# A change to a kernel

A Trainium2 kernel in Tile. Each change is traced through the code before it is run; then its result is given, and at the end why.

## The inputs

From the reference program:

~~~python
D_MODEL = 1024
BATCH = 1
SEQ = 2048
DEPTH = 2
N_A_LAYERS = DEPTH // 2
N_B_LAYERS = DEPTH - N_A_LAYERS
GLA_HEADS = 4
GLA_KEY_DIM = D_MODEL // 2
GLA_VAL_DIM = D_MODEL
GLA_HEAD_K = GLA_KEY_DIM // GLA_HEADS
GLA_HEAD_V = GLA_VAL_DIM // GLA_HEADS
GLA_GATE_RANK = 16
GLA_GATE_NORMALIZER = 16.0
GLA_CHUNK = 64
GLA_SPLITS = [GLA_KEY_DIM, 2 * GLA_KEY_DIM, 2 * GLA_KEY_DIM + GLA_VAL_DIM, 2 * GLA_KEY_DIM + 2 * GLA_VAL_DIM]
GLA_IN_DIM = 2 * GLA_KEY_DIM + 2 * GLA_VAL_DIM + GLA_GATE_RANK
SB_HEADS = 16
SB_HEAD_DIM = D_MODEL // SB_HEADS
SB_WIDTH = SB_HEADS * SB_HEAD_DIM
SB_QBLOCK = 128
RMS_EPS = 1e-6
kernel_name = 'yoco_gla_stickbreaking_adaln'
_first_inputs = setup_inputs
_narrow_inputs = setup_inputs
~~~

The reference program's inputs, by name, type and shape:

~~~text
x: float32 [1, 2048, 1024]
c: float32 [1, 1024]
norm_gain: float32 [2, 1024]
w_ada: float32 [2, 1024, 3072]
b_ada: float32 [2, 3072]
gla_w_in: float32 [1, 1024, 3088]
gla_w_gk2: float32 [1, 16, 512]
gla_b_gk: float32 [1, 512]
gla_o_gain: float32 [1, 256]
gla_w_out: float32 [1, 1024, 1024]
kv_gain: float32 [1024]
kv_w_ada: float32 [1024, 2048]
kv_b_ada: float32 [2048]
w_kv: float32 [1024, 2048]
sb_w_in: float32 [1, 1024, 2048]
sb_w_out: float32 [1, 1024, 1024]
final_gain: float32 [1024]
~~~

## The kernel

This version passes the check below.

~~~python
from contextlib import ExitStack
import numpy as np
import concourse.bass as bass
import concourse.tile as tile
from concourse import mybir
from concourse._compat import with_exitstack
F32 = mybir.dt.float32
F32R = mybir.dt.float32r
AF = mybir.ActivationFunctionType
ALU = mybir.AluOpType
PSUM = bass.MemoryType.PSUM
DRAM = bass.MemoryType.DRAM
P = 128
D = 1024
KT = D // P
SEQ = 2048
TG = 512
NG = SEQ // TG
GH = 4
GV = 256
SBP = 8
EPS = 1e-6
VECS = (("c", 8), ("b_ada", 48), ("norm_gain", 16), ("kv_b_ada", 16), ("kv_gain", 8),
        ("final_gain", 8), ("b_gk", 4), ("o_gain", 2))
GN = 16.0
QS = 128.0 ** -0.5
SCALE_B = 64.0 ** -0.5
@with_exitstack
def yoco_kernel(ctx: ExitStack, tc: tile.TileContext, I: dict, O: dict):
    nc = tc.nc
    cpool = ctx.enter_context(tc.tile_pool(name="cpool", bufs=1))
    act = ctx.enter_context(tc.tile_pool(name="act", bufs=12))
    wraw = ctx.enter_context(tc.tile_pool(name="wraw", bufs=3))
    wsp = ctx.enter_context(tc.tile_pool(name="wsp", bufs=10))
    m4 = ctx.enter_context(tc.tile_pool(name="m4", bufs=14))
    m2 = ctx.enter_context(tc.tile_pool(name="m2", bufs=22))
    pl = ctx.enter_context(tc.tile_pool(name="pl", bufs=4, space=PSUM))
    pz = ctx.enter_context(tc.tile_pool(name="pz", bufs=2, space=PSUM))
    pw = ctx.enter_context(tc.tile_pool(name="pw", bufs=2, space=PSUM))
    po = pl
    dram = ctx.enter_context(tc.tile_pool(name="dram", bufs=1, space=DRAM))
    def t2(name, dt=F32):
        return m2.tile([P, TG], dt, tag="m2", name=name)
    def t4(name, shape, dt=F32):
        return m4.tile(shape, dt, tag="m4", name=name)
    def tact(name):
        return act.tile([P, 2, TG], F32R, tag="act", name=name)
    def bank(pool, name):
        return pool.tile([P, 512], F32, tag=pool.name, name=name)
    ctx.enter_context(tc.manual_schedule(engines={mybir.EngineType.PE}))
    ident = cpool.tile([P, P], F32, tag="ident", name="ident")
    nc.gpsimd.memset(ident, 1.0)
    nc.gpsimd.affine_select(ident, ident, pattern=[[-1, P]], compare_op=ALU.is_equal,
                            fill=0.0, base=0, channel_multiplier=1)
    mean_d = cpool.tile([P, P], F32, tag="mean_d", name="mean_d")
    nc.vector.memset(mean_d, 1.0 / D)
    mean_v = cpool.tile([P, P], F32, tag="mean_v", name="mean_v")
    nc.vector.memset(mean_v, 1.0 / GV)
    ones = cpool.tile([P, 1], F32, tag="ones", name="ones")
    nc.vector.memset(ones, 1.0)
    epsc = cpool.tile([P, 1], F32, tag="epsc", name="epsc")
    nc.vector.memset(epsc, EPS)
    vecs = cpool.tile([P, sum(n for _, n in VECS)], F32, tag="vecs", name="vecs")
    nc.sync.dma_start(vecs, I["vecs"])
    off, V = 0, {}
    for name, n in VECS:
        V[name] = vecs[:, off:off + n]
        off += n
    c_col, b_ada, norm_gain = V["c"], V["b_ada"], V["norm_gain"]
    kv_b_ada, kv_gain, final_gain = V["kv_b_ada"], V["kv_gain"], V["final_gain"]
    b_gk, o_gain = V["b_gk"], V["o_gain"]
    s_col = cpool.tile([P, KT], F32, tag="s_col", name="s_col")
    nc.scalar.activation(s_col, c_col, AF.Sigmoid)
    nc.vector.tensor_tensor(s_col, s_col, c_col, op=ALU.mult)
    mods = {}
    def load_half(name, src, hf):
        raw = wraw.tile([P, 4, 256], F32, tag="wraw", name=f"wr_{name}_{hf}")
        nc.sync.dma_start(raw, src[:, 4 * hf:4 * hf + 4, :])
        hi = wsp.tile([P, 4, 256], F32R, tag="wsp", name=f"wh_{name}_{hf}")
        lo = wsp.tile([P, 4, 256], F32R, tag="wsp", name=f"wl_{name}_{hf}")
        return raw, hi, lo
    def load_split(name, src):
        out = []
        for hf in range(2):
            raw, hi, lo = load_half(name, src, hf)
            nc.scalar.activation(hi, raw, AF.Copy)
            nc.vector.tensor_tensor(lo, raw, hi.bitcast(F32), op=ALU.subtract)
            out += [(hi[:, j], lo[:, j]) for j in range(4)]
        return out
    def load_scaled(name, src, out, mod, acc):
        a, b = mod
        for hf in range(2):
            raw, hi, lo = load_half(name, src, hf)
            out += [(hi[:, j], lo[:, j]) for j in range(4)]
            for j in range(4):
                kt = 4 * hf + j
                s = a[:, kt:kt + 1]
                nc.scalar.activation(hi[:, j], raw[:, j], AF.Copy, scale=s)
                nc.vector.scalar_tensor_tensor(lo[:, j], raw[:, j], s, hi[:, j].bitcast(F32),
                                               op0=ALU.mult, op1=ALU.subtract)
                s = b[:, kt:kt + 1]
                if kt == 0:
                    nc.vector.tensor_scalar(acc, raw[:, j], s, None, op0=ALU.mult)
                else:
                    nc.vector.scalar_tensor_tensor(acc, raw[:, j], s, acc, op0=ALU.mult, op1=ALU.add)
                yield
    def mm3(out, w, blk, x, order=range(KT), first=True, last=True):
        end = len(order) - 1
        for i, kt in enumerate(order):
            hi, lo = w[kt]
            hi = hi[:, blk * P:(blk + 1) * P]
            lo = lo[:, blk * P:(blk + 1) * P]
            nc.tensor.matmul(out, hi, x[kt][0], start=first and i == 0, stop=False)
            nc.tensor.matmul(out, hi, x[kt][1], start=False, stop=False)
            nc.tensor.matmul(out, lo, x[kt][0], start=False, stop=last and i == end)
            yield
    def urgent():
        return tc.high_priority(offset=1000)
    def result(gen):
        while True:
            try:
                next(gen)
            except StopIteration as e:
                return e.value
    def run(gen):
        for _ in gen:
            pass
    def chain(*gens):
        for x in gens:
            yield from x
    def weave(main, *sides):
        for i, _ in enumerate(main):
            for gen, start, every in sides:
                if i >= start and (i - start) % every == 0:
                    next(gen, None)
    def sumsq_steps(name, xs):
        acc = t2(f"ss_{name}")
        for i, x in enumerate(xs):
            if i == 0:
                nc.scalar.activation(acc, x, AF.Square)
            else:
                s = t2(f"sq_{name}_{i}")
                nc.scalar.activation(s, x, AF.Square)
                nc.vector.tensor_tensor(acc, acc, s, op=ALU.add)
            yield
        return acc
    def rstd(name, sq, mean):
        ms = bank(po, f"ms_{name}")
        sq = sq if isinstance(sq, list) else [sq]
        for i, x in enumerate(sq):
            nc.tensor.matmul(ms, mean, x, start=i == 0, stop=i == len(sq) - 1)
        r = t2(f"r_{name}")
        q = t2(f"rq_{name}")
        nc.scalar.activation(r, ms, AF.Ln, bias=epsc)
        nc.scalar.activation(r, r, AF.Exp, scale=-0.5)
        nc.scalar.activation(q, r, AF.Square)
        nc.vector.scalar_tensor_tensor(q, ms, epsc, q, op0=ALU.add, op1=ALU.mult)
        nc.vector.tensor_scalar(q, q, -0.5, 1.5, op0=ALU.mult, op1=ALU.add)
        nc.vector.tensor_tensor(r, r, q, op=ALU.mult)
        return r
    def split(hi, lo, src):
        nc.scalar.activation(hi, src, AF.Copy)
        nc.vector.tensor_tensor(lo, src, hi.bitcast(F32), op=ALU.subtract)
        return hi, lo
    def ada_rows(name, w, j, pool):
        acc = t4(f"aa_{name}_{j}", [P, D])
        for kt in range(KT):
            raw = pool.tile([P, D], F32, tag=pool.name, name=f"wa_{name}_{j}_{kt}")
            nc.sync.dma_start(raw, w[kt * P:(kt + 1) * P, j * D:(j + 1) * D])
            s = s_col[:, kt:kt + 1]
            if kt == 0:
                nc.vector.tensor_scalar(acc, raw, s, None, op0=ALU.mult)
            else:
                nc.vector.scalar_tensor_tensor(acc, raw, s, acc, op0=ALU.mult, op1=ALU.add)
            yield
        return acc
    def ada_sum(pc, acc):
        for f in range(8):
            nc.tensor.matmul(pc[:, f:f + 1], acc[:, f * P:(f + 1) * P], ones, start=True, stop=True)
    def new_cond(name, n):
        mods[name] = cpool.tile([P, 8 * n], F32, tag=f"cond_{name}", name=f"cond_{name}")
        return mods[name]
    def ada(name, w, b, j0, n):
        cond = new_cond(name, n)
        for j in range(n):
            acc = yield from ada_rows(name, w, j0 + j, wraw)
            for _ in range(3):
                yield
            pc = bank(po, f"pc_{name}_{j}")
            ada_sum(pc, acc)
            nc.vector.tensor_tensor(cond[:, 8 * j:8 * j + 8], pc[:, 0:8],
                                    b[:, 8 * (j0 + j):8 * (j0 + j) + 8], op=ALU.add)
            yield
    def modulation(name, gain, cond):
        a = cpool.tile([P, KT], F32, tag=f"a_{name}", name=f"a_{name}")
        nc.vector.scalar_tensor_tensor(a, cond[:, 8:16], 1.0, gain, op0=ALU.add, op1=ALU.mult)
        return a, cond[:, 0:8]
    x1_d = [dram.tile([P, KT, TG], F32, tag=f"x1_{g}", name=f"x1_{g}") for g in range(NG)]
    xn_d = [dram.tile([P, KT, 2, TG], F32, tag=f"xn_{g}", name=f"xn_{g}") for g in range(NG)]
    og_d = [dram.tile([P, SBP, TG], F32, tag=f"og_{g}", name=f"og_{g}") for g in range(NG)]
    def load_x(g, i, name="x"):
        t = t4(f"{name}_{g}_{i}", [P, 2, TG])
        nc.sync.dma_start(t, I["x"][g][:, 2 * i:2 * i + 2, :])
        return [t[:, 0], t[:, 1]]
    def normed_in(T):
        r = rstd(f"x{T.g}", T.ss, mean_d)
        yield
        yield
        for i in range(4):
            xs = load_x(T.g, i, "xx")
            for j in range(2):
                modulate(T, 2 * i + j, xs[j], r)
                yield
    def modulate(T, kt, src, r):
        a, b = mods["l0m"]
        a, b = a[:, kt:kt + 1], b[:, kt:kt + 1]
        name = f"h_{T.g}_{kt}"
        h = tact(name) if kt < 4 else t4(name, [P, 2, TG], F32R)
        xn = t2(f"xn_{T.g}_{kt}")
        if r is not None:
            nc.vector.tensor_tensor(xn, src, r, op=ALU.mult)
            src = xn
        if r is None and kt % 2:
            nc.vector.tensor_scalar(xn, src, a, b, op0=ALU.mult, op1=ALU.add)
        else:
            nc.scalar.activation(xn, src, AF.Identity, bias=b, scale=a)
        T.hs.append(split(h[:, 0], h[:, 1], xn))
    def start():
        T = start_group(0)
        xs = sum((load_x(0, i) for i in range(4)), [])
        sq = []
        for kt in range(KT):
            sq.append(t2(f"sq_x0_{kt}"))
            nc.scalar.activation(sq[kt], xs[kt], AF.Square)
        r = rstd("x0", sq, mean_d)
        for kt in range(KT):
            eng = nc.gpsimd if kt % 2 else nc.vector
            eng.tensor_tensor(xs[kt], xs[kt], r, op=ALU.mult)
        w = I["w_ada"][0]
        accs = [None, None]
        accs[0] = yield from ada_rows("l0", w, 0, act)
        cond = new_cond("l0", 2)
        pc = bank(po, "pc_l0")
        rows = ada_rows("l0", w, 1, act)
        for _ in range(4):
            next(rows)
        ada_sum(pc[:, 0:8], accs[0])
        accs[1] = yield from rows
        ada_sum(pc[:, 8:16], accs[1])
        with urgent():
            nc.vector.tensor_tensor(cond, pc[:, 0:16], b_ada[:, 0:16], op=ALU.add)
            mods["l0m"] = modulation("l0", norm_gain[:, 0:8], cond)
        gate_weights()
        ahead.append(next(blocks))
        for kt in range(KT):
            modulate(T, kt, xs[kt], None)
        return T
    masks = cpool.tile([P, 2, TG], mybir.dt.bfloat16, tag="masks", name="masks")
    nc.gpsimd.memset(masks, 1.0)
    nc.gpsimd.memset(masks[:, 0].rearrange("p (c t) -> p c t", t=64)[:, :, 0:1], 0.0)
    nc.gpsimd.memset(masks[:, 1].rearrange("p (c t) -> p c t", t=128)[:, :, 0:1], 0.0)
    states = [t4(f"state{i}", [P, GH, GV]) for i in range(2)]
    nc.gpsimd.memset(states[0], 0.0)
    lrw = cpool.tile([P, KT, 32], F32R, tag="lrw", name="lrw")
    gk2 = cpool.tile([32, 512], F32, tag="gk2", name="gk2")
    def gate_weights():
        raw = m2.tile([P, KT, 16], F32, tag="m2", name="lrw_raw")
        nc.sync.dma_start(raw, I["w_lr"])
        nc.scalar.activation(lrw[:, :, 0:16], raw, AF.Copy)
        nc.vector.tensor_tensor(lrw[:, :, 16:32], raw, lrw[:, :, 0:16].bitcast(F32), op=ALU.subtract)
        nc.sync.dma_start(gk2[0:16], I["w_gk2"])
        nc.sync.dma_start(gk2[16:32], I["w_gk2"])
    def gate_low_rank(T):
        pr = bank(po, f"plr_{T.g}")
        for kt in range(KT):
            nc.tensor.matmul(pr[0:32], lrw[:, kt], T.hs[kt][0], start=kt == 0, stop=False)
            nc.tensor.matmul(pr[0:32], lrw[:, kt], T.hs[kt][1], start=False, stop=kt == KT - 1)
        T.lr = t2(f"lr_{T.g}")
        with urgent():
            nc.vector.tensor_copy(T.lr[0:32], pr[0:32])
    def gate(T, h):
        n = f"{T.g}_{h}"
        u = bank(po, f"u_{n}")
        nc.tensor.matmul(u, gk2[:, h * P:(h + 1) * P], T.lr[0:32], start=True, stop=True)
        bg = b_gk[:, h:h + 1]
        gk = t2(f"gk_{n}")
        e = t2(f"e_{n}")
        nc.vector.tensor_scalar(gk, u, bg, 0.0, op0=ALU.add, op1=ALU.min)
        nc.scalar.activation(e, u, AF.Abs, bias=bg)
        nc.scalar.activation(e, e, AF.Exp, scale=-1.0)
        nc.scalar.activation(e, e, AF.Ln, bias=1.0)
        nc.vector.tensor_tensor(gk, gk, e, op=ALU.subtract)
        b64 = e
        b128 = t2(f"b128_{n}")
        b64c = b64.rearrange("p (c t) -> p c t", t=64)
        b128c = b128.rearrange("p (c t) -> p c t", t=128)
        nc.vector.tensor_tensor_scan(b64, masks[:, 0], gk, 0.0, ALU.mult, ALU.add)
        nc.vector.tensor_tensor_scan(b128, masks[:, 1], gk, 0.0, ALU.mult, ALU.add)
        bl = m2.tile([P, 8], F32, tag="bl", name=f"bl_{n}", bufs=2)
        nc.vector.tensor_scalar(bl[:, 0:4], b128c[:, :, 127], 1.0 / GN, None, op0=ALU.mult)
        nc.vector.tensor_scalar(bl[:, 4:8], b64c[:, 0::2, 63], 1.0 / GN, None, op0=ALU.mult)
        G = Piece()
        G.ke, G.kf, G.kn, G.qe, G.qf = gk, t2(f"kf_{n}"), t2(f"kn_{n}"), b64, b128
        nc.scalar.activation(G.ke, b64, AF.Exp, scale=-1.0 / GN)
        for s in range(4):
            nc.scalar.activation(G.kf[:, s * P:(s + 1) * P], b128[:, s * P:(s + 1) * P], AF.Exp,
                                 bias=bl[:, s:s + 1], scale=-1.0 / GN)
            nc.scalar.activation(G.kn[:, s * 64:(s + 1) * 64], b64c[:, 2 * s, :], AF.Exp,
                                 bias=bl[:, 4 + s:5 + s], scale=-1.0 / GN)
        nc.scalar.activation(G.qe, b64, AF.Exp, scale=1.0 / GN)
        nc.scalar.activation(G.qf, b128, AF.Exp, scale=1.0 / GN)
        G.dec = m2.tile([P, 4], F32, tag="dec", name=f"dec_{n}", bufs=3)
        nc.scalar.activation(G.dec, bl[:, 0:4], AF.Exp)
        T.G[h] = G
    def qkv(T, h):
        n = f"{T.g}_{h}"
        wv = next_weight()
        v = t4(f"v_{n}", [P, 4, GV])
        for half in range(2):
            pv = bank(pl, f"pv_{n}_{half}")
            for s in range(2):
                tb = 2 * half + s
                o = pv[:, s * GV:(s + 1) * GV]
                for kt in range(KT):
                    hi, lo = wv[kt]
                    xh = T.hs[kt][0][:, tb * P:(tb + 1) * P]
                    xl = T.hs[kt][1][:, tb * P:(tb + 1) * P]
                    nc.tensor.matmul(o, xh, hi, start=kt == 0, stop=False)
                    nc.tensor.matmul(o, xh, lo, start=False, stop=False)
                    nc.tensor.matmul(o, xl, hi, start=False, stop=kt == KT - 1)
                    if kt % 2:
                        yield
            with urgent():
                nc.scalar.activation(v[:, 2 * half:2 * half + 2], pv, AF.Copy)
        wkq = next_weight()
        G = T.G[h]
        G.v = v
        pk = bank(pl, f"pk_{n}")
        yield from mm3(pk, wkq, 0, T.hs)
        with urgent():
            nc.vector.tensor_tensor(G.ke, pk, G.ke, op=ALU.mult)
            kn = G.kn[:, 0:256].rearrange("p (c t) -> p c t", t=64)
            nc.vector.tensor_tensor(kn, pk.rearrange("p (c t) -> p c t", t=64)[:, 0::2, :], kn, op=ALU.mult)
            nc.vector.tensor_tensor(G.kf, pk, G.kf, op=ALU.mult)
        pq = bank(pl, f"pq_{n}")
        yield from mm3(pq, wkq, 1, T.hs)
        with urgent():
            nc.vector.scalar_tensor_tensor(G.qe, pq, QS, G.qe, op0=ALU.mult, op1=ALU.mult)
            nc.vector.scalar_tensor_tensor(G.qf, pq, QS, G.qf, op0=ALU.mult, op1=ALU.mult)
    def gla(T, h):
        n = f"{T.g}_{h}"
        G = T.G.pop(h)
        psc = bank(pw, f"psc_{n}")
        for s in range(4):
            c0 = s * P
            nc.tensor.matmul(psc[:, c0:c0 + P], G.ke[:, c0:c0 + P], G.qe[:, c0:c0 + P], start=True, stop=True)
            nc.tensor.matmul(psc[0:64, c0 + 64:c0 + P], G.kn[:, s * 64:(s + 1) * 64],
                             G.qe[:, c0 + 64:c0 + P], start=True, stop=True)
            yield
        sc = t2(f"sc_{n}")
        with urgent():
            nc.scalar.activation(sc, psc, AF.Copy)
        sc3 = sc.rearrange("p (c t) -> p c t", t=P)
        nc.gpsimd.affine_select(sc3, sc3, pattern=[[0, 4], [1, P]], compare_op=ALU.is_ge,
                                fill=0.0, base=0, channel_multiplier=-1)
        pkt = bank(pw, f"pkt_{n}")
        for s in range(4):
            nc.tensor.transpose(pkt[:, s * P:(s + 1) * P], G.kf[:, s * P:(s + 1) * P], ident)
        kft = t2(f"kft_{n}")
        with urgent():
            nc.vector.tensor_copy(kft, pkt)
        for _ in range(T.gap):
            yield
        pos = [bank(pz, f"po_{n}_{v2}") for v2 in range(2)]
        old, new = states[T.g % 2][:, h], states[(T.g + 1) % 2][:, h]
        part = t4(f"st_{n}", [P, 3, GV])
        st = [old] + [part[:, i] for i in range(3)] + [new]
        for s in range(4):
            cols = slice(s * P, (s + 1) * P)
            for v2 in range(2):
                nc.tensor.matmul(pos[v2][:, cols], G.v[:, s, v2 * P:(v2 + 1) * P], sc[:, cols],
                                 start=s == 0, stop=False)
            if s % 2 == 0:
                pst = bank(pw, f"pst_{n}_{s}")
            inc = pst[:, (s % 2) * GV:(s % 2 + 1) * GV]
            nc.tensor.matmul(inc, kft[:, cols], G.v[:, s], start=True, stop=True)
            with urgent():
                nc.vector.scalar_tensor_tensor(st[s + 1], st[s], G.dec[:, s:s + 1], inc,
                                               op0=ALU.mult, op1=ALU.add)
            yield
        for _ in range(T.gap - 2):
            yield
        for s in range(4):
            cols = slice(s * P, (s + 1) * P)
            for v2 in range(2):
                nc.tensor.matmul(pos[v2][:, cols], st[s][:, v2 * P:(v2 + 1) * P], G.qf[:, cols],
                                 start=False, stop=s == 3)
            yield
        with urgent():
            ss = result(sumsq_steps(f"o{n}", pos))
        for _ in range(T.gap - 2):
            yield
        r = rstd(f"o{n}", ss, mean_v)
        on = t4(f"on_{n}", [P, 2, TG])
        for v2 in range(2):
            nc.vector.scalar_tensor_tensor(on[:, v2], pos[v2], o_gain[:, v2:v2 + 1], r,
                                           op0=ALU.mult, op1=ALU.mult)
        T.on[h] = on
        yield
    def out_gate(T, h):
        n = f"{T.g}_{h}"
        wg = next_weight()
        for v2 in range(2):
            pg = bank(pl, f"pg_{n}_{v2}")
            yield from mm3(pg, wg, v2, T.hs)
            sg = t2(f"sg_{n}_{v2}")
            nc.scalar.activation(sg, pg, AF.Sigmoid)
            nc.vector.tensor_tensor(sg, pg, sg, op=ALU.mult)
            T.sg[h, v2] = sg
    def gated(T, h):
        on = T.on.pop(h)
        for v2 in range(2):
            sg = T.sg.pop((h, v2))
            nc.vector.tensor_tensor(sg, on[:, v2], sg, op=ALU.mult)
            og = tact(f"og_{T.g}_{h}_{v2}")
            T.og.append(split(og[:, 0], og[:, 1], sg))
    def out_proj(T):
        g = T.g
        gt = mods["g0"]
        T.x1 = []
        for fp in range(4):
            w = next_weight()
            x1 = t4(f"x1_{g}_{fp}", [P, 2, TG])
            nc.sync.dma_start(x1, I["x"][g][:, 2 * fp:2 * fp + 2, :])
            py = [bank(pl, f"py_{g}_{2 * fp + j}") for j in range(2)]
            for hf in range(2) if fp == 0 else ():
                for j in range(2):
                    yield from mm3(py[j], w, j, T.og, range(4 * hf, 4 * hf + 4), hf == 0, hf == 1)
            for j in range(2):
                f = 2 * fp + j
                if fp:
                    yield from mm3(py[j], w, j, T.og)
                nc.vector.scalar_tensor_tensor(x1[:, j], py[j], gt[:, f:f + 1], x1[:, j],
                                               op0=ALU.mult, op1=ALU.add)
                T.x1.append(x1[:, j])
            nc.sync.dma_start(x1_d[g][:, 2 * fp:2 * fp + 2, :], x1)
    def normed_out(T):
        g = T.g
        ss = yield from sumsq_steps(f"y{g}", T.x1)
        for _ in range(10):
            yield
        r = rstd(f"y{g}", ss, mean_d)
        for f in range(KT):
            nc.vector.tensor_tensor(T.x1[f], T.x1[f], r, op=ALU.mult)
            xn = tact(f"x1n_{g}_{f}")
            split(xn[:, 0], xn[:, 1], T.x1[f])
            nc.sync.dma_start(xn_d[g][:, f], xn.bitcast(F32))
            yield
    class Piece:
        pass
    def start_group(g):
        T = Piece()
        T.g, T.hs, T.G, T.on, T.sg, T.og = g, [], {}, {}, {}, []
        T.gap = 8
        return T
    def squares_in(T):
        T.ss = yield from sumsq_steps(f"x{T.g}", (x for i in range(4) for x in load_x(T.g, i)))
    def call(f, *a):
        f(*a)
        yield
    def weight_blocks():
        for g in range(NG):
            seq = [("v", 0), ("kq", 0), ("v", 1), ("kq", 1), ("v", 2), ("kq", 2), ("g", 0),
                   ("v", 3), ("kq", 3), ("g", 1), ("g", 2), ("g", 3)] + [("out0", i) for i in range(4)]
            for kind, i in seq:
                yield load_split(f"{kind}{g}_{i}", I["w_" + kind][i])
    blocks = weight_blocks()
    ahead = []
    def next_weight():
        if not ahead:
            ahead.append(next(blocks))
        w = ahead.pop()
        n = next(blocks, None)
        if n is not None:
            ahead.append(n)
        return w
    sides = []
    def spawn(gen, delay=0, every=1):
        sides.append([gen, delay, every])
        return gen
    def play(main):
        for _ in main:
            for f in list(sides):
                if f[1] > 0:
                    f[1] -= 1
                else:
                    f[1] = f[2] - 1
                    try:
                        next(f[0])
                    except StopIteration:
                        sides.remove(f)
    def heads(T):
        for h in range(GH):
            while T.ready <= h:
                yield
            yield from gla(T, h)
    def gates(T):
        for h in range(GH):
            while h not in T.on or (h, 1) not in T.sg:
                yield
            gated(T, h)
            yield
    def is_ready(T):
        T.ready += 1
        yield
    def layer0():
        T = result(start())
        after = iter(())
        slow = ada("g0", I["w_ada"][0], b_ada, 2, 1)
        for g in range(NG):
            gate_low_rank(T)
            T.ready = 0
            spawn(slow, 3, 8)
            spawn(call(gate, T, 0), 1)
            spawn(after, 6, 2)
            mix, gat = spawn(heads(T)), spawn(gates(T))
            N = start_group(g + 1) if g + 1 < NG else None
            for h, g_h in ((0, ()), (1, ()), (2, (0,)), (3, (1, 2, 3))):
                if h + 1 < GH:
                    spawn(call(gate, T, h + 1), 20)
                yield from qkv(T, h)
                spawn(is_ready(T), 5)
                for i in g_h:
                    if i == 2 and N:
                        spawn(squares_in(N), 2, 2)
                    yield from out_gate(T, i)
            run(mix)
            run(gat)
            into = normed_in(N) if N else prepare_pair(0)
            spawn(into, 4, 5 if N else 4)
            yield from out_proj(T)
            run(into)
            run(slow)
            after = normed_out(T)
            if g == 0:
                slow = ada("kv", I["kv_w_ada"], kv_b_ada, 0, 2)
            if g == 1:
                mods["kvm"] = modulation("kv", kv_gain, mods["kv"])
                slow = ada("l1", I["w_ada"][1], b_ada[:, 24:48], 0, 3)
            if g == 2:
                mods["l1m"] = modulation("l1", norm_gain[:, 8:16], mods["l1"])
                mods["g1"] = mods["l1"][:, 16:24]
            T = N
        last.append(after)
    A, B = slice(0, 64), slice(64, 128)
    def new_weights(p):
        W = Piece()
        W.acc = t2(f"wacc_{p}").rearrange("p (i f) -> p i f", i=2)
        W.w, W.bias = {}, [None, None]
        return W
    def pair_weights(p, W, i):
        which, m = (("w_kv", "kvm"), ("w_qg", "l1m"))[i]
        W.w[which] = []
        return load_scaled(f"{which}{p}", I[which][p], W.w[which], mods[m], W.acc[:, i])
    def pair_bias(p, W, i):
        if W.bias[i] is None:
            pb = bank(pl, f"pb_{p}_{i}")
            W.bias[i] = m2.tile([P, 2], F32, tag="wbias", name=f"wbias_{p}_{i}", bufs=4)
            for j in range(2):
                nc.tensor.matmul(pb[:, j:j + 1], W.acc[:, i, j * P:(j + 1) * P], ones,
                                 start=True, stop=True)
            nc.vector.tensor_copy(W.bias[i], pb[:, 0:2])
        return W.bias[i][:, 0:1], W.bias[i][:, 1:2]
    LIN_STEPS = 4 * KT + 1
    def pair_linear(p, g, W, Ls):
        L = Piece()
        prev = Ls[g - 1] if g else None
        Ls.append(L)
        xs = []
        for kt in range(KT):
            x = tact(f"xb_{p}_{g}_{kt}")
            nc.sync.dma_start(x.bitcast(F32), xn_d[g][:, kt])
            xs.append((x[:, 0], x[:, 1]))
        n = f"{p}_{g}"
        pv = bank(pl, f"lv_{n}")
        yield from mm3(pv, W.w["w_kv"], 1, xs)
        bk, bv = pair_bias(p, W, 0)
        vt = t2(f"vt_{n}")
        nc.scalar.activation(vt, pv, AF.Identity, bias=bv)
        L.last = m2.tile([P, 1], F32, tag="vlast", name=f"vl_{n}", bufs=2)
        nc.gpsimd.tensor_copy(L.last, vt[:, TG - 1:TG])
        dv = t2(f"dv_{n}")
        nc.vector.tensor_tensor(dv[:, 1:], vt[:, 1:], vt[:, 0:TG - 1], op=ALU.subtract)
        if prev is None:
            nc.gpsimd.tensor_copy(dv[:, 0:1], vt[:, 0:1])
        else:
            nc.gpsimd.tensor_tensor(dv[:, 0:1], vt[:, 0:1], prev.last, op=ALU.subtract)
        pk = bank(pl, f"lk_{n}")
        yield from mm3(pk, W.w["w_kv"], 0, xs)
        L.k = t4(f"k_{n}", [P, 2, TG], F32R)
        nc.scalar.activation(L.k[A, 0], pk[A], AF.Identity, bias=bk[A])
        nc.scalar.activation(L.k[B, 1], pk[B], AF.Identity, bias=bk[B])
        nc.vector.scalar_tensor_tensor(L.k[B, 0], pk[A], bk[A], L.k[A, 0].bitcast(F32),
                                       op0=ALU.add, op1=ALU.subtract)
        nc.vector.scalar_tensor_tensor(L.k[A, 1], pk[B], bk[B], L.k[B, 1].bitcast(F32),
                                       op0=ALU.add, op1=ALU.subtract)
        pq = bank(pl, f"lq_{n}")
        yield from mm3(pq, W.w["w_qg"], 0, xs)
        bq, bgt = pair_bias(p, W, 1)
        L.q = t4(f"q_{n}", [P, 2, TG], F32R)
        L.ql = t2(f"ql_{n}", F32R)
        nc.scalar.activation(L.q[A, 0], pq[A], AF.Identity, bias=bq[A])
        nc.scalar.activation(L.q[B, 1], pq[B], AF.Identity, bias=bq[B])
        nc.gpsimd.dma_start(L.q[B, 0].bitcast(F32), L.q[A, 0].bitcast(F32))
        nc.gpsimd.dma_start(L.q[A, 1].bitcast(F32), L.q[B, 1].bitcast(F32))
        nc.vector.scalar_tensor_tensor(L.ql[A], pq[A], bq[A], L.q[A, 0].bitcast(F32),
                                       op0=ALU.add, op1=ALU.subtract)
        nc.vector.scalar_tensor_tensor(L.ql[B], pq[B], bq[B], L.q[B, 1].bitcast(F32),
                                       op0=ALU.add, op1=ALU.subtract)
        pg = bank(pl, f"lg_{n}")
        for i, _ in enumerate(mm3(pg, W.w["w_qg"], 1, xs)):
            yield
            if i == 5:
                pd = bank(pl, f"pd_{n}")
                for s in range(4):
                    nc.tensor.transpose(pd[:, s * P:(s + 1) * P], dv[:, s * P:(s + 1) * P], ident)
                L.v = t4(f"v2_{n}", [P, 4, 2, 2, 64], F32R)
                pd4 = pd.rearrange("p (s h d) -> p s h d", s=4, h=2)
                nc.scalar.activation(L.v[:, :, :, 0], pd4, AF.Copy)
                nc.vector.tensor_tensor(L.v[:, :, :, 1], pd4, L.v[:, :, :, 0].bitcast(F32), op=ALU.subtract)
        L.g = t2(f"g_{n}")
        nc.scalar.activation(L.g, pg, AF.Sigmoid, bias=bgt)
        nc.vector.scalar_tensor_tensor(L.g, pg, bgt, L.g, op0=ALU.add, op1=ALU.mult)
    class Unit:
        def __init__(self, p, g, h, c, Ls, before):
            self.p, self.g, self.h, self.c = p, g, h, c
            self.Ls, self.before = Ls, before
            self.diag = c == g
            self.n = f"{p}_{g}_{h}_{c}"
            self.S, self.split = [], []
        def scores(self, tb):
            L, h, diag = self.Ls[self.g], self.h, self.diag
            k = self.Ls[self.c].k
            mine = slice(64 * h, 64 * h + 64)
            w = (tb + 1) * P if diag else TG
            tcol = slice(tb * P, (tb + 1) * P)
            z = bank(pz, f"z_{self.n}_{tb}")[:, 0:w]
            nc.tensor.matmul(z, L.q[:, h, tcol], k[:, h, 0:w], start=True, stop=False)
            nc.tensor.matmul(z, L.ql[mine, tcol], k[mine, h, 0:w], start=False, stop=True)
            s_ = t2(f"S_{self.n}_{tb}")
            s = s_[:, 0:w]
            nc.scalar.activation(s, z, AF.Sigmoid, scale=SCALE_B)
            nc.scalar.activation(z, z, AF.Sigmoid, scale=-SCALE_B)
            if diag:
                nc.gpsimd.affine_select(s[:, w - P:], s[:, w - P:], pattern=[[-1, P]],
                                        compare_op=ALU.is_gt, fill=0.0, base=0, channel_multiplier=1)
            nc.vector.tensor_tensor_scan(s[:, ::-1], z[:, ::-1], s[:, ::-1],
                                         0.0 if diag else self.before.S[tb][:, 0:1], ALU.mult, ALU.add)
            self.S.append(s_)
        def turn(self, sb):
            t0 = sb if self.diag else 0
            pt = bank(pw, f"pt_{self.n}_{sb}")
            for tb in range(t0, 4):
                nc.tensor.transpose(pt[:, tb * P:(tb + 1) * P], self.S[tb][:, sb * P:(sb + 1) * P], ident)
            hi = t2(f"sh_{self.n}_{sb}", F32R)[:, t0 * P:]
            lo = t2(f"sl_{self.n}_{sb}", F32R)[:, t0 * P:]
            nc.scalar.activation(hi, pt[:, t0 * P:], AF.Copy)
            nc.vector.tensor_tensor(lo, pt[:, t0 * P:], hi.bitcast(F32), op=ALU.subtract)
            self.split.append((hi, lo))
        def values(self, sb):
            if self.diag and sb == 0:
                self.o = bank(po, f"o_{self.n}")
            elif sb == 0:
                self.o = self.before.o
            t0 = sb if self.diag else 0
            o = self.o[:, t0 * P:]
            v = self.Ls[self.c].v[:, sb, self.h].rearrange("p a d -> p (a d)")
            hi, lo = self.split[sb]
            nc.tensor.matmul(o, v, hi, start=self.diag and sb == 0, stop=False)
            nc.tensor.matmul(o, v, lo, start=False, stop=self.c == 0 and sb == 3)
            if self.c == 0 and sb == 3:
                self.finish()
        def finish(self):
            p, g, h = self.p, self.g, self.h
            L = self.Ls[g]
            mine = slice(64 * h, 64 * h + 64)
            other = slice(64 - 64 * h, 128 - 64 * h)
            if h == 0:
                L.o = t2(f"oB_{p}_{g}")
            tmp = t2(f"ot_{p}_{g}_{h}")
            nc.scalar.activation(tmp[mine], self.o[other], AF.Copy)
            nc.vector.tensor_tensor(L.o[mine], self.o[mine], tmp[mine], op=ALU.add)
            if h == 1:
                nc.vector.tensor_tensor(L.o, L.o, L.g, op=ALU.mult)
                if p < SBP - 1:
                    nc.sync.dma_start(og_d[g][:, p], L.o)
                else:
                    last_ogs[g][p] = split(t2(f"ogh_{g}", F32R), t2(f"ogl_{g}", F32R), L.o)
    FINAL_STEPS = 9 * KT + 11 + SBP - 1
    last_ogs = {g: {} for g in range(NG)}
    def final_inputs(g):
        for i in range(SBP - 1):
            og = tact(f"ogs_{g}_{i}")
            raw = og[:, 1].bitcast(F32)
            nc.sync.dma_start(raw, og_d[g][:, i, :])
            last_ogs[g][i] = split(og[:, 0], og[:, 1], raw)
            yield
    def final(g):
        gt = mods["g1"]
        ogs = last_ogs[g]
        x2s = []
        ahead = [load_split(f"f{g}_0", I["w_out1"][0])]
        for fp in range(4):
            w = ahead.pop()
            if fp < 3:
                ahead.append(load_split(f"f{g}_{fp + 1}", I["w_out1"][fp + 1]))
            x2 = t4(f"x2_{g}_{fp}", [P, 2, TG])
            nc.sync.dma_start(x2, x1_d[g][:, 2 * fp:2 * fp + 2, :])
            pys = [bank(pl, f"pf_{g}_{2 * fp + j}") for j in range(2)]
            for hf in range(2):
                for j in range(2):
                    yield from mm3(pys[j], w, j, ogs, range(4 * hf, 4 * hf + 4), hf == 0, hf == 1)
            for j in range(2):
                f = 2 * fp + j
                nc.vector.scalar_tensor_tensor(x2[:, j], pys[j], gt[:, f:f + 1], x2[:, j],
                                               op0=ALU.mult, op1=ALU.add)
                x2s.append(x2[:, j])
        ss = yield from sumsq_steps(f"f{g}", x2s)
        for _ in range(10 if g < NG - 1 else 0):
            yield
        r = rstd(f"f{g}", ss, mean_d)
        for f in range(KT):
            nc.vector.scalar_tensor_tensor(x2s[f], x2s[f], final_gain[:, f:f + 1], r,
                                           op0=ALU.mult, op1=ALU.mult)
            nc.sync.dma_start(O["y"][g][:, f, :], x2s[f])
    LAG_T, LAG_V = 4 + 1, 1
    Ws = {}
    def prepare_pair(p):
        Ws[p] = new_weights(p)
        for i in range(2):
            yield from pair_weights(p, Ws[p], i)
    def layer1(after):
        Ls = {p: [] for p in range(SBP)}
        weave(pair_linear(0, 0, Ws[0], Ls[0]), (after, 2, 4))
        turns, values = [], []
        final_all = chain(*[f(g) for g in range(NG - 1) for f in (final_inputs, final)])
        def step(gens, at):
            for f in gens:
                gen, n, f0, f1 = f[:4]
                want = min(n, int(n * (at - f0) / (f1 - f0) + 1e-6))
                while f[4] < want:
                    next(gen, None)
                    f[4] += 1
        for p in range(SBP):
            for g in range(NG):
                units = []
                for h in range(2):
                    before = None
                    for c in range(g, -1, -1):
                        before = Unit(p, g, h, c, Ls[p], before)
                        units.append(before)
                fill = [[after, 26, 0, 1, 0]] if p == 0 and g < 2 else []
                if p == SBP - 1 and g:
                    if g == 1:
                        fill.append([chain(*[pair_linear(p, i, Ws[p], Ls[p]) for i in (2, 3)]),
                                     2 * LIN_STEPS, 0, 1, 0])
                    else:
                        at = (LAG_T + LAG_V + 2) / (4 * len(units))
                        fill.append([final_all, FINAL_STEPS * (1.3 if g == 2 else 1.7), at, 1, 0])
                elif g + 1 < NG:
                    fill.append([pair_linear(p, g + 1, Ws[p], Ls[p]), LIN_STEPS, 0, 1, 0])
                elif p + 1 < SBP:
                    fill.append([pair_weights(p + 1, Ws[p + 1], 1), KT, 0, 0.4, 0])
                    fill.append([pair_linear(p + 1, 0, Ws[p + 1], Ls[p + 1]), LIN_STEPS, 0, 1, 0])
                if g == 2 and p + 1 < SBP:
                    Ws[p + 1] = new_weights(p + 1)
                    fill.append([pair_weights(p + 1, Ws[p + 1], 0), KT, 0.5, 1, 0])
                steps = [(u, j) for u in units for j in range(4)]
                for i, (u, j) in enumerate(steps):
                    u.scores(j)
                    turns.append((u, j))
                    step(fill, (i + 0.5) / len(steps))
                    if len(values) > LAG_V:
                        v = values.pop(0)
                        v[0].values(v[1])
                    step(fill, (i + 1) / len(steps))
                    if len(turns) > LAG_T:
                        t = turns.pop(0)
                        t[0].turn(t[1])
                        values.append(t)
                for f in fill:
                    if f[0] is not final_all and (f[0] is not after or g):
                        run(f[0])
        while turns or values:
            if turns:
                t = turns.pop(0)
                t[0].turn(t[1])
                values.append(t)
            if len(values) > (LAG_V if turns else 0):
                v = values.pop(0)
                v[0].values(v[1])
        run(final_all)
        run(chain(final_inputs(NG - 1), final(NG - 1)))
    last = []
    play(layer0())
    layer1(last[0])
def _col(a):
    a = np.asarray(a).reshape(-1)
    return np.ascontiguousarray(a.reshape(-1, P).T)
def _blocks(w, n):
    w = np.asarray(w)
    return np.ascontiguousarray(w.reshape(KT, P, w.shape[1] // n, n).transpose(2, 1, 0, 3))
def _pair(a, b, n=P):
    return np.ascontiguousarray(np.concatenate([_blocks(a, n), _blocks(b, n)], axis=3))
def layout(inp):
    inp = {k: np.asarray(v) for k, v in inp.items()}
    wi = inp["gla_w_in"][0]
    kd = 512
    return {
        "x": np.ascontiguousarray(inp["x"][0].reshape(NG, TG, KT, P).transpose(0, 3, 2, 1)),
        "vecs": np.concatenate([_col(inp[{"b_gk": "gla_b_gk", "o_gain": "gla_o_gain"}.get(name, name)])
                                for name, _ in VECS], axis=1),
        "w_ada": inp["w_ada"],
        "kv_w_ada": inp["kv_w_ada"],
        "w_kq": _pair(wi[:, kd:2 * kd], wi[:, 0:kd]),
        "w_v": _blocks(wi[:, 2 * kd:2 * kd + D], 256),
        "w_g": _blocks(wi[:, 2 * kd + D:2 * kd + 2 * D], 256),
        "w_lr": _blocks(wi[:, 2 * kd + 2 * D:], 16)[0],
        "w_gk2": inp["gla_w_gk2"][0],
        "w_out0": _blocks(inp["gla_w_out"][0], 256),
        "w_kv": _pair(inp["w_kv"][:, :D], inp["w_kv"][:, D:]),
        "w_qg": _pair(inp["sb_w_in"][0][:, :D], inp["sb_w_in"][0][:, D:]),
        "w_out1": _blocks(inp["sb_w_out"][0], 256),
    }
def kernel(**inputs):
    import concourse.bacc as _bacc
    from concourse.bass_utils import run_bass_kernel_spmd as _run
    nc = _bacc.Bacc("TRN2", target_bir_lowering=False, num_devices=1)
    arrays, I = {}, {}
    for name, a in layout(inputs).items():
        arrays[f"in_{name}_dram"] = a = np.ascontiguousarray(a)
        I[name] = nc.dram_tensor(f"in_{name}_dram", a.shape, mybir.dt.from_np(a.dtype), kind="ExternalInput").ap()
    O = {"y": nc.dram_tensor("out_y_dram", (NG, P, KT, TG), F32, kind="ExternalOutput").ap()}
    with tile.TileContext(nc) as tc:
        yoco_kernel(tc, I, O)
    r = _run(nc, [arrays], core_ids=[0])
    y = r.results[0]["out_y_dram"]
    return np.ascontiguousarray(y.transpose(0, 3, 2, 1).reshape(1, SEQ, D))
~~~

## The check

Each version is built for the chip and then run in the instruction-level simulator with its race detector on. The run must end, and the outputs must be finite and agree with the reference within bounds. A version can fail by a data race, a semaphore race, a deadlock, NaN or inf, wrong values, a read of memory that it has not written, or a refusal by the build. The simulator fills memory that was never written with NaN and refuses most reads of bytes that still belong to an earlier tile. Tile gives a tile its slot at its first write; tiles of one tag take their slots in the order in which the code first writes them, while other ready work may be reordered; a deadlock over slots is found when the kernel is built.

## Change 1, to the kernel above

~~~diff
--- before.py
+++ after.py
@@ -608,15 +608,16 @@
         yield from mm3(pq, W.w["w_qg"], 0, xs)
         bq, bgt = pair_bias(p, W, 1)
         L.q = t4(f"q_{n}", [P, 2, TG], F32R)
-        L.ql = t2(f"ql_{n}", F32R)
+        L.ql = [t2(f"ql{h}_{n}", F32R) for h in range(2)]
         nc.scalar.activation(L.q[A, 0], pq[A], AF.Identity, bias=bq[A])
         nc.scalar.activation(L.q[B, 1], pq[B], AF.Identity, bias=bq[B])
-        nc.gpsimd.dma_start(L.q[B, 0].bitcast(F32), L.q[A, 0].bitcast(F32))
-        nc.gpsimd.dma_start(L.q[A, 1].bitcast(F32), L.q[B, 1].bitcast(F32))
-        nc.vector.scalar_tensor_tensor(L.ql[A], pq[A], bq[A], L.q[A, 0].bitcast(F32),
+        nc.vector.scalar_tensor_tensor(L.ql[0][A], pq[A], bq[A], L.q[A, 0].bitcast(F32),
                                        op0=ALU.add, op1=ALU.subtract)
-        nc.vector.scalar_tensor_tensor(L.ql[B], pq[B], bq[B], L.q[B, 1].bitcast(F32),
+        nc.vector.scalar_tensor_tensor(L.ql[1][B], pq[B], bq[B], L.q[B, 1].bitcast(F32),
                                        op0=ALU.add, op1=ALU.subtract)
+        for x in (L.q[:, 0], L.q[:, 1]), L.ql:
+            nc.sync.dma_start(x[0][B].bitcast(F32), x[0][A].bitcast(F32))
+            nc.sync.dma_start(x[1][A].bitcast(F32), x[1][B].bitcast(F32))
         pg = bank(pl, f"lg_{n}")
         for i, _ in enumerate(mm3(pg, W.w["w_qg"], 1, xs)):
             yield
@@ -641,12 +642,11 @@
         def scores(self, tb):
             L, h, diag = self.Ls[self.g], self.h, self.diag
             k = self.Ls[self.c].k
-            mine = slice(64 * h, 64 * h + 64)
             w = (tb + 1) * P if diag else TG
             tcol = slice(tb * P, (tb + 1) * P)
             z = bank(pz, f"z_{self.n}_{tb}")[:, 0:w]
             nc.tensor.matmul(z, L.q[:, h, tcol], k[:, h, 0:w], start=True, stop=False)
-            nc.tensor.matmul(z, L.ql[mine, tcol], k[mine, h, 0:w], start=False, stop=True)
+            nc.tensor.matmul(z, L.ql[h][:, tcol], k[:, h, 0:w], start=False, stop=True)
             s_ = t2(f"S_{self.n}_{tb}")
             s = s_[:, 0:w]
             nc.scalar.activation(s, z, AF.Sigmoid, scale=SCALE_B)
~~~

### Trace

**Step 1. The hunks.**
- `L.ql` changes from one F32R tile to a list of two, `ql0` and `ql1`, both `[128, 512]` under tag `m2` (22 slots).
- The two `nc.gpsimd.dma_start` calls for the `L.q` mirrors are removed.
- The two low-part subtractions now write `L.ql[0][A]` and `L.ql[1][B]`.
- A loop adds four `nc.sync.dma_start` calls, mirroring `L.q` and `L.ql` between partitions 0-63 and 64-127.
- In `scores`, `mine` goes and the second matmul reads `L.ql[h][:, tcol]` against `k[:, h, 0:w]`, over K=128 instead of 64. The z bank (`pz`) is the same.

**Step 2. What the loop executes.** `for x in (L.q[:, 0], L.q[:, 1]), L.ql:` iterates over a pair of views, then the list.
- Trip 1 copies `L.q[A,0]` to `L.q[B,0]`, then `L.q[B,1]` to `L.q[A,1]`. These are the moves of the removed lines.
- Trip 2 copies `ql0[A]` to `ql0[B]`, then `ql1[B]` to `ql1[A]`.

Each side is 64 partitions by 512 floats, bitcast to F32. The Trainium skill's DMA page confines casting DMAs to the GpSimd path; both dtypes are F32 here, so the sync queue is legal. Dim 0 selects the partitions, and source and destination halves are disjoint.

**Step 3. Are all bytes written before they are read?** `scores` with h=0 reads all 128 rows of `ql0`: rows 0-63 come from the vector subtraction, rows 64-127 from the DMA. With h=1, rows 64-127 of `ql1` come from the subtraction and rows 0-63 from the DMA. `k[:, 0]` has `k[A,0]` from the activation and `k[B,0]` from the subtraction; `k[:, 1]` mirrors that. Nothing is unwritten. `mine` in `scores` has no remaining reader, and `finish` defines its own.

**Step 4. Are the values right?** For h=0, `k[A,0]` is the high part and `k[B,0]` the low part. The first matmul gives qhi·khi + qhi·klo. The second was qlo·khi and is now qlo·khi + qlo·klo, which is the full product. Head 1 is symmetric. The result moves slightly closer to the reference.

**Step 5. Ordering.** The DMAs now come after the subtractions that read `L.q[A,0]` and `L.q[B,1]`, and overwrite neither. Subtraction to DMA to matmul is a plain tile dependency, for which Tile makes the waits. The removed gpsimd DMAs carried no hand-written wait. Two DMAs on one queue are unordered in completion, but no mirror reads another's output. The start/stop flags on z are unchanged: one group in its own bank.

**Step 6. Slots of `m2`.** Pool space is unchanged, but each live L holds one more slot. Does the count pass 22 in a way that blocks?
Per step i, `turn` runs on step i-5 and `values` trails by one or two. A non-diagonal unit keeps four S tiles until its turn 3, so at a unit's first score S is 4+4+1=9. Split pairs take 4.
- Pairs 0-6, late in g=2 or g=3: 9 + 4 + current `g`,`ql` 3 + next `dv` 1 + next `ql` 2 + `wacc` 1 + `oB` 1 = 21. Fits.
- Pair 7, g=1, i=12: linear 2 is complete and linear 3 has `dv` (chain step 41 of 66). 9 + 4 + L1 3 + L2 3 + dv 1 + `ogh_0`/`ogl_0` 2 = 22.
- i=13, when `ql_3` appears (chain step 57): S 6, splits 2, L1 3, L2 3, dv 1, og 2, new 2 = 19.
- i=14, turn: S 6 + splits 4 + those 11 + `oB` 1 = 22. At i=15 scores, 22 again. Fits.

**Step 7. Pair 7, g=2, i=4.** S of the last g=1 unit 4, first g=2 unit 4, new 1; splits 4; L1.g 1; `oB_7_1` 1; L2 3; L3 3; og_0 2. The sum is 23 in code order, one over. Does this stop the build?
The 23rd tile is S of step 4, first written by `nc.scalar.activation(s, z, ...)`. The PE's fixed order does not wait on that write: after the z matmuls come those of `v[0].values(v[1])`, whose split pair already exists and whose `o` bank is open. The final fill begins only at 8/24. Those matmuls release two slots, and S gets one.

**Step 8. The turn right after.** `sh`/`sl` would again be numbers 22 and 23. Both are written from `pt`, so the transposes have already read the old unit's four S tiles for the last time (sb=3; the next unit is a fresh diagonal with `before` None). Four slots are free by then.

**Step 9. Pair 7, g=2, i=12 and i=16.** 9 + 4 + L2 3 + L3 3 + og_0 and og_1 4 = 23. The PE work between z and `values` is final's `mm3`, which reads `act` and `wsp` tiles and existing og tiles and writes `pl`; it needs no new `m2` tile. `values` then frees a pair, and the turn frees four S. Near x=18, og_0 has gone before `sumsq_steps` takes its tiles: 6+2+6+2+2+2=20. At `rstd` near x=20.5: S 6, splits 4, L 6, `oB` 1, og_1 2, r and q 2 = 21 once the mean matmul has consumed ss.

**Step 10. Pair 7, g=3, and pair 0.** At g=3 only one L remains once the last g=2 unit has finished: at most 9+4+3+og_2 2+`oB` 1+ss, r, q 3=22, with ss released by its matmul. In pair 0 `normed_out` mostly runs in g=0, where all units are diagonal and few S tiles exist. Neither binds.

**Step 11. Weighing.** No race, unwritten read or value error appears. The riskiest point is the extra `m2` pressure in pair 7, where the code-order count reaches 23; the `values` matmuls, independent of the waiting S tile, close it. The riskiest new access is the full-height read of `L.ql[h]`, closed by `nc.sync.dma_start(x[0][B]..., x[0][A]...)` and its twin. The forecast is a pass, with slot deadlock as the residual risk.

Verdict before the run: it passes the check (chance of passing: 80 in 100).

### Result

The version passed the check.

## Why change 1 passed

A near version deadlocked:

~~~text
DeadlockException: Deadlock detected!
Tile x2_0_2_24332 (needed by I-24333, InstDMACopy from kernel.py::718) is waiting for a slot of tag 'm4' of pool 'm4' (bufs=14); all of that tag's slots are held by k_7_0_22638, k_7_1_23159, k_7_2_23461, k_7_3_23742, q_7_2_23524, q_7_3_23808, ql_7_2_23525, ql_7_3_23809, v2_7_0_22961, v2_7_1_23287, v2_7_2_23586, v2_7_3_23879, x2_0_0_24126, x2_0_1_24228.
[cut]
~~~

From that version to this one:

~~~diff
--- before.py
+++ after.py
@@ -609,14 +609,14 @@
         bq, bgt = pair_bias(p, W, 1)
         L.q = t4(f"q_{n}", [P, 2, TG], F32R)
-        L.ql = t4(f"ql_{n}", [P, 2, TG], F32R)
+        L.ql = [t2(f"ql{h}_{n}", F32R) for h in range(2)]
         nc.scalar.activation(L.q[A, 0], pq[A], AF.Identity, bias=bq[A])
         nc.scalar.activation(L.q[B, 1], pq[B], AF.Identity, bias=bq[B])
-        nc.vector.scalar_tensor_tensor(L.ql[A, 0], pq[A], bq[A], L.q[A, 0].bitcast(F32),
+        nc.vector.scalar_tensor_tensor(L.ql[0][A], pq[A], bq[A], L.q[A, 0].bitcast(F32),
                                        op0=ALU.add, op1=ALU.subtract)
-        nc.vector.scalar_tensor_tensor(L.ql[B, 1], pq[B], bq[B], L.q[B, 1].bitcast(F32),
+        nc.vector.scalar_tensor_tensor(L.ql[1][B], pq[B], bq[B], L.q[B, 1].bitcast(F32),
                                        op0=ALU.add, op1=ALU.subtract)
-        for x in L.q, L.ql:
-            nc.gpsimd.dma_start(x[B, 0].bitcast(F32), x[A, 0].bitcast(F32))
-            nc.gpsimd.dma_start(x[A, 1].bitcast(F32), x[B, 1].bitcast(F32))
+        for x in (L.q[:, 0], L.q[:, 1]), L.ql:
+            nc.sync.dma_start(x[0][B].bitcast(F32), x[0][A].bitcast(F32))
+            nc.sync.dma_start(x[1][A].bitcast(F32), x[1][B].bitcast(F32))
         pg = bank(pl, f"lg_{n}")
         for i, _ in enumerate(mm3(pg, W.w["w_qg"], 1, xs)):
@@ -647,5 +647,5 @@
             z = bank(pz, f"z_{self.n}_{tb}")[:, 0:w]
             nc.tensor.matmul(z, L.q[:, h, tcol], k[:, h, 0:w], start=True, stop=False)
-            nc.tensor.matmul(z, L.ql[:, h, tcol], k[:, h, 0:w], start=False, stop=True)
+            nc.tensor.matmul(z, L.ql[h][:, tcol], k[:, h, 0:w], start=False, stop=True)
             s_ = t2(f"S_{self.n}_{tb}")
             s = s_[:, 0:w]
~~~

The easiest place to break was slot pressure in pair 7. In the near version each `L.ql` took an `m4` slot. The message lists 4 `k`, 4 `v2`, 2 `q`, 2 `ql` and 2 `x2` tiles: 14 of 14, with `x2_0_2` waiting.

All four `x2` tiles of a `final` must be live together, because `x2s` is rescaled only after `rstd`. The held `q` and `ql` tiles are read by later `scores`. PE is under `manual_schedule`, so those matmuls sit behind final's own. Likely these wait for `pl` banks, whose reader needs the missing `x2` tile.

Here `L.ql = [t2(f"ql{h}_{n}", F32R) for h in range(2)]` takes `ql` out of `m4`: 4+4+2+4 = 14, an exact fit. Against the passing kernel, `m4` is untouched.

The cost is one more `m2` slot per live group. The code-order count reaches 23 against 22 at pair 7, g=2. The `values` matmuls come before any PE instruction that needs the waiting S tile, and they release a split pair. The subtractions and the mirror DMAs together write every half that the full-height `L.ql[h][:, tcol]` reads. The slot rule is the task's and the message's; the counts are the code's.

On a chip. No chip run of this version is shown, and a pass in the simulator leaves that open.

The trace in hindsight. Steps 6 to 9 decided it: the `m2` recount, and the finding that the tile over 22 waits on something PE can still issue. Recounted, with one tile less for the current L than Steps 6 and 9 give it, since its `ql0` has no reader once the h=0 scores are done: 9+4+2+3+1+2 = 21 at g=1, i=12; 9+4+1+1+3+3+2 = 23 at g=2, i=4; 9+4+2+3+4 = 22 at g=2, i=12. The gap is `m4`, never counted, although it stands at exactly 14 and is where the near version stopped; the change leaves it as in the passing kernel. Step 10 leaves out `og_1` early in g=3; with it, 9+4+3+4 = 20 at i=12, which still fits. The pass settles the doubt about slot deadlock in both tags.

To carry over. When a tile that outlives a group is enlarged or moved to another tag, count that tag's live tiles where the groups' operands overlap the final stage. If the count passes `bufs`, check whether the fixed PE order can still reach the instruction that frees a slot.
